# A change to a kernel

A Trainium2 kernel in raw Bass. Each change is traced through the code before it is run; then its result is given, and at the end why.

## The inputs

From the reference program:

~~~python
D_MODEL = 1024
BATCH = 1
SEQ = 2048
DEPTH = 2
DEC_BATCH = 8
DEC_SEQ = 4
PAST_LEN = 2048
PAGE_SIZE = 128
A_HEADS = 8
A_KV_HEADS = 2
A_GROUP = A_HEADS // A_KV_HEADS
A_HEAD_DIM = 64
WINDOW = 128
A_ROT_DIM = A_HEAD_DIM // 4
ROPE_THETA_A = 500000.0
B_HEADS = 4
B_DK = 128
B_DV = 128
RET_CHUNK = 128
ROPE_THETA_B = 10000.0
EPS = 1e-6
A_WIDTH = A_HEADS * A_HEAD_DIM
A_KV_WIDTH = A_KV_HEADS * A_HEAD_DIM
B_QK_WIDTH = B_HEADS * B_DK
B_V_WIDTH = B_HEADS * B_DV
MIX_WIDTH = A_WIDTH + B_V_WIDTH
SPLITS = (A_WIDTH, A_KV_WIDTH, A_KV_WIDTH, A_WIDTH, B_QK_WIDTH, B_QK_WIDTH, B_V_WIDTH, B_V_WIDTH)
IN_WIDTH = A_WIDTH + 2 * A_KV_WIDTH + A_WIDTH + 2 * B_QK_WIDTH + 2 * B_V_WIDTH
kernel_name = 'hymba_swa_sink_retention_step'
_drawn_inputs = setup_inputs
def setup_inputs(seed: int = 0) -> dict:
    key = jax.random.key(seed)
    ks = jax.random.split(key, 11)
    w_buf = min(WINDOW, PAST_LEN)
    f32 = jnp.float32
    return {
        'x_prompt': jax.random.normal(ks[0], (BATCH, SEQ, D_MODEL), f32),
        'x_sample': jax.random.normal(ks[1], (DEC_BATCH, DEC_SEQ, D_MODEL), f32),
        'cache_swa_k': jax.random.normal(ks[2], (DEPTH, DEC_BATCH, w_buf, A_KV_HEADS, A_HEAD_DIM), f32),
        'cache_swa_v': jax.random.normal(ks[3], (DEPTH, DEC_BATCH, w_buf, A_KV_HEADS, A_HEAD_DIM), f32),
        'state_ret': 0.5 * jax.random.normal(ks[4], (DEPTH, DEC_BATCH, B_HEADS, B_DK, B_DV), f32),
        'w_in': jax.random.normal(ks[5], (DEPTH, D_MODEL, IN_WIDTH), f32) * (D_MODEL ** -0.5),
        'w_out': jax.random.normal(ks[6], (DEPTH, MIX_WIDTH, D_MODEL), f32) * (MIX_WIDTH ** -0.5),
        'norm_g': 1.0 + 0.02 * jax.random.normal(ks[7], (DEPTH, D_MODEL), f32),
        'q_norm_g': 1.0 + 0.02 * jax.random.normal(ks[8], (DEPTH, A_HEAD_DIM), f32),
        'k_norm_g': 1.0 + 0.02 * jax.random.normal(ks[9], (DEPTH, A_HEAD_DIM), f32),
        'sinks': 0.5 * jax.random.normal(ks[10], (DEPTH, A_HEADS), f32),
    }
def setup_inputs(seed=0):
    import zlib
    import numpy as np
    out = dict(_drawn_inputs(seed))
    spreads = {}
    factors = {'q_norm_g': 8.0, 'sinks': 47.389}
    for name, (base, spread) in spreads.items():
        noise = np.random.default_rng([zlib.crc32(name.encode()), seed]).standard_normal(out[name].shape)
        drawn = base * np.exp(spread * noise) if base else spread * noise
        out[name] = jnp.asarray(drawn.astype(out[name].dtype))
    for name, factor in factors.items():
        out[name] = (out[name] * factor).astype(out[name].dtype)
    return out
~~~

## The kernel

This version passes the check below. Parts that the changes do not touch are left out, as marked.

~~~python
import concourse.bass as bass
from concourse import mybir
from contextlib import ExitStack
F32 = mybir.dt.float32
F16 = mybir.dt.float16
BF16 = mybir.dt.bfloat16
I32 = mybir.dt.int32
U16 = mybir.dt.uint16
ALU = mybir.AluOpType
ACT = mybir.ActivationFunctionType
AX = mybir.AxisListType
D_MODEL, SEQ, DEPTH, DEC_BATCH, DEC_SEQ, PAST = 1024, 2048, 2, 8, 4, 2048
A_HEADS, A_KV, A_DIM, WINDOW = 8, 2, 64, 128
A_GROUP = A_HEADS // A_KV
ROT = A_DIM // 4
B_HEADS, DK, DV = 4, 128, 128
EPS = 1e-6
P = 128
KT = D_MODEL // P
TILES = SEQ // P
STEPS = TILES + 1
NS = DEC_BATCH * DEC_SEQ
ROWS = SEQ + NS
# ... lines 24 to 27 left out
N_B = 4 * 2 * DK
N_O = D_MODEL
SHIFT = 512
H_SCALE = 2.0 ** 10
# ... lines 32 to 56 left out
def constants():
# ... lines 58 to 62 left out
    for name, theta, half in (("a", 500000.0, ROT // 2), ("b", 10000.0, DK // 2)):
# ... lines 64 to 86 left out
    cols = np.zeros((P, 32))
# ... lines 88 to 90 left out
    for h in range(B_HEADS):
# ... lines 92 to 97 left out
        for o, x in ((12, qs * qs / DV), (16, qs), (20, ks)):
            cols[:, o + h] = np.tile(x, P // NS)
# ... lines 100 to 103 left out
class Step:
    def __init__(self, c, i=0, at=0):
        self.v, self.half, self.par = c + 2 * i, c // 2 + i, c % 2
        self.fixed = isinstance(i, int)
        self.sample = self.fixed and c == at
        self.first = self.fixed and c == (1 if at == 0 else 0)
        self.rows = NS if self.sample else P
        self.tile = self.v - 1 if not self.fixed or c > at else c
        self.col = SEQ if self.sample else self.tile * P
        self.c, self.i, self.at = c, i, at
    def __add__(self, d):
        return Step(self.c + d, self.i, self.at)
# ... lines 116 to 122 stand in the diff
    return Step(c, i, SAMPLE_AT)
class Chain:
    def __init__(self, eng, sem, links, times):
        self.eng, self.sem, self.links, self.base, self.n = eng, sem, links, times * links, 0
    def __call__(self, ins):
        self.n += 1
        ins.then_inc(self.sem, 1)
# ... lines 130 to 139 stand in the diff
    with ExitStack() as ctx:
        def sb(name, shape, dt=F32):
            return ctx.enter_context(nc.sbuf_tensor(name, shape, dt))
        def sem(name):
            return ctx.enter_context(nc.semaphore(name))
        hT = sb("hT", [P, 2, KT, ROWS], F16)
        w_a = sb("w_a", [P, SHIFT + KT * N_A])
        w_b = sb("w_b", [P, SHIFT + KT * N_B])
        land = sb("land", [P, 2, 2 * A_W + 2 * KV_W])
        mix = sb("mix", [P, 2, A_W])
        r1 = sb("r1", [P, 4096])
        r2 = sb("r2", [P, 4384])
# ... lines 152 to 155 left out
        t_cols, eye = sb("t_cols", [P, 32]), sb("eye", [P, P])
# ... lines 157 to 167 left out
        cs = {k: sb(f"cs_{k}", [P, 8]) for k in ("A", "B0", "B1", "O")}
        ss, rs, rt = sb("ss", [P, 10]), sb("rs", [P, 2, 10]), sb("rt", [P, 10])
# ... lines 170 to 176 stand in the diff
        knew = r1[:, 3072:3072 + 2 * NS].rearrange("p (g n) -> p g n", g=2)
        stS = r1[:, 0:2048].rearrange("p (h b v) -> p h b v", h=2, b=DEC_BATCH)
# ... lines 179 to 182 left out
        xt_ = r1[:, 2048:4096].rearrange("p (b n) -> p b n", b=2)
# ... lines 184 to 193 left out
        osq = r2[:, 640:896]
        state = r2[:, 896:1152]
# ... lines 196 to 204 stand in the diff
        xh = land[:, 1, 0:1024].bitcast(F16).rearrange("p (e n) -> p e n", e=2)
        xjunk = land[:, 0, 0:1024]
        PA, PB, TK, S0, S1, X0, X1, OB = (
            ctx.enter_context(nc.psum_tensor(n, [P, 512], F32))
# ... lines 209 to 215 stand in the diff
        w_max, w_all, w_sc, qk_ld = sem("w_max"), sem("w_allreduced"), sem("w_scales"), sem("qk_gains_loaded")
        w_hi, w_lo = sem("w_hi"), sem("w_lo")
        a_qk, a_tk, a_te = sem("a_qk_ready"), sem("a_transposed"), sem("a_transposes_out")
        s_ct, s_ce = sem("cached_keys_transposed"), sem("cached_keys_out")
        qk_hi, qk_lo = sem("qk_hi"), sem("qk_lo")
        a_s, a_sm, a_ex = sem("a_scores"), sem("a_masked"), sem("a_probs")
        a_pt, a_po, a_pv, a_mx = sem("a_probsT"), sem("a_probsT_out"), sem("a_pv"), sem("a_mixed")
        a_pl = sem("a_probsT_lo")
        b_qk, b_tk, b_te = sem("b_qk_ready"), sem("b_transposed"), sem("b_transposes_out")
        b_st, b_dm, b_o = sem("b_scoresT"), sem("b_decayed"), sem("b_out")
        b_su, b_sq, b_mx, b_vb = sem("b_state"), sem("b_squares"), sem("b_mixed"), sem("b_vbd")
        mix_out = (sem("mix_out0"), sem("mix_out1"))
        kv_out, st_out, sts_out = sem("kv_out"), sem("state_out"), sem("sample_state_out")
        kvs_out, kc_out = sem("kv_sample_out"), sem("cache_shift_out")
        ckv_ld, sts_ld = sem("cache_loaded"), sem("sample_state_loaded")
        mx_ld, x_ld = (sem("mixed_loaded0"), sem("mixed_loaded1")), (sem("x_loaded0"), sem("x_loaded1"))
        y_out = (sem("y_out0"), sem("y_out1"))
# ... lines 233 to 240 stand in the diff
        ch_ams, ch_bo, ch_om = sem("chain_a_mix_sample"), sem("chain_b_out"), sem("chain_o_scale")
        ch_ou, ch_p, ch_h = sem("chain_o_unscale"), sem("chain_prologue"), sem("chain_h")
        ch_l, ch_asp = sem("chain_layer"), sem("chain_a_softmax_prompt")
        ch_g, ch_v, ch_sr = sem("chain_gains"), sem("chain_v"), sem("chain_sample_rope")
# ... lines 245 to 253 left out
            return (L * 2 + hb(ph)) * STEPS + s.v
        def hn(L, s):
# ... lines 256 to 265 stand in the diff
            return mT[s.par if s.fixed and s.c < SAMPLE_AT else 1 - s.par]
        def mh_of(s):
# ... lines 268 to 275 stand in the diff
            return (s.par + 1) % 2 if ph == "B0" else s.par
        def mix_count(ph, L, s):
            p = lpar(ph, s)
            return L * MIX_OUT[p] + MIX_OUT0[ph][p] + s.half + 1
        def piece(ph, L, s, p):
            if s.sample:
                return L * PIECES + PIECE0[ph] + 2 * s.at
            n = 3 if ph == "A" else 2
            if s.fixed and s.c < s.at:
                return L * PIECES + PIECE0[ph] + s.c * n + p
            return L * PIECES + PIECE0[ph] + 1 - n + s.v * n + p
# ... lines 287 to 293 left out
            return PP[PIECE0[ph] % 2][j * NS:(j + 1) * NS, :]
        def apiece(ph, L, s, p):
# ... lines 296 to 301 stand in the diff
            return SLOT[kind][:, :].bitcast(F16)[:, run(o, n)]
        def raw(kind, k, c=None):
# ... lines 304 to 306 left out
        def wparts(L, kind, k=KT, c=0):
            before = sum(W_CHUNKS[b] for b in BLOCKS[:BLOCKS.index(kind)])
            return L * sum(W_CHUNKS.values()) + before + k * len(CH[kind]) + c
        def hcols(s):
            return slice(s.col, s.col + s.rows) if s.fixed else bass.ds(s.col, P)
        def alone(eng, semaphore, value):
            eng.wait_ge(semaphore, value)
            eng.sem_inc(alone_count, 1)
        win = w_in.rearrange("l (k p) n -> l p k n", p=P)
        wout = w_out.rearrange("l (k p) n -> l p k n", p=P)
        def load_weights(eng, kind, layer):
            def cols(k, c0, n):
# ... lines 319 to 339 left out
        def _(pe):
            def proj(ph, L, s, p, k0, k1):
# ... lines 342 to 344 left out
                if k0 == 0:
                    pe.wait_ge(dve_piece, j)
# ... lines 347 to 353 stand in the diff
                            lhs = mT_of(s)[:, part * KT + k, 0:s.rows]
                        else:
# ... lines 356 to 362 left out
            def proj_sample(ph, L):
                s = Step(0) if ph == "A" else mid(SAMPLE_AT)
                j0 = piece(ph, L, s, 0)
                pe.wait_ge(dve_piece, j0 + 1 if ph == "A" else j0)
# ... lines 367 to 373 stand in the diff
                        if ph == "A":
                            cols = [w16(ph, k, c, wpart) for c in range(3)]
                        else:
                            cols = [w16(ph, k, c, wpart)[:, o:o + 256] for c in range(2) for o in (0, 256)]
# ... lines 378 to 489 left out
            def b_OS(ph, L, s):
# ... lines 491 to 512 left out
                for h in range(2):
# ... lines 514 to 518 left out
                    else:
# ... lines 520 to 535 stand in the diff
                        proj(ph, L, s, p, half * KT // 2, (half + 1) * KT // 2)
                        for work in f[2 * p + half]:
# ... lines 538 to 576 left out
            def b_work(ph, L, s):
# ... lines 578 to 594 stand in the diff
                a_step(L, Step(2), a_work(L, Step(2)))
                with pe.Fori(0, (STEPS - 3) // 2) as i:
# ... lines 597 to 632 left out
                pe.wait_ge(w_lo, wparts(L, "O"))
                step2("O", L, T0, [[lambda: b_ST("B1", L, F)], [lambda: b_OS("B1", L, F)], [], []])
                step2("O", L, T1, none)
                proj_sample("O", L)
# ... lines 637 to 643 stand in the diff
        def _(v):
            V = nc.vector
            def rsqrt(ch, x, y, t):
                ch(V.tensor_scalar(y.bitcast(I32), x.bitcast(I32), 1, None, ALU.logical_shift_right))
                V.tensor_scalar(x, x, -0.5, None, ALU.mult)
                ch(V.tensor_scalar(y.bitcast(I32), y.bitcast(I32), -1.0, MAGIC, ALU.mult, ALU.add))
                for _ in range(NEWTON):
                    ch(V.tensor_tensor(t, y, y, ALU.mult))
                    ch(V.tensor_tensor(t, t, x, ALU.mult))
                    ch(V.scalar_tensor_tensor(out=y, in0=t, scalar=1.5, in1=y, op0=ALU.add, op1=ALU.mult))
# ... lines 654 to 660 left out
            def w_absmax(L, kind, k):
                v.wait_ge(w_ld[k // 4], 64 * (wn(L, kind) + 3 + 2 * L))
                last = V.tensor_reduce(w_mx[:, k:k + 1], raw(kind, k), AX.X, ALU.max, apply_absolute_value=True)
                if k == KT - 1:
                    last.then_inc(ch_wm, 1)
            def w_top(L, kind):
                n = 2 * wn(L, kind)
                v.wait_ge(ch_wm, n + 1)
                V.tensor_tensor(w_mx[:, :], w_mx[:, :], ones[:, :] if kind == "O" else g_cur[:, :],
                                ALU.mult).then_inc(ch_wm, 1)
                v.wait_ge(ch_wm, n + 2)
                V.tensor_reduce(w_m1[:, :], w_mx[:, :], AX.X, ALU.max,
                                apply_absolute_value=True).then_inc(w_max, 1)
            def w_low(L, kind, k, c):
                v.wait_ge(w_hi, wparts(L, kind, k, c) + 1)
                V.scalar_tensor_tensor(out=w16(kind, k, c, 1), in0=raw(kind, k, c), scalar=w_gs[:, run(k, 1)],
                                       in1=w16(kind, k, c, 0), op0=ALU.mult, op1=ALU.subtract).then_inc(w_lo, 1)
            def w_scale(L, kind):
                ch = Chain(v, ch_ws, 4, wn(L, kind))
                v.wait_ge(w_all, wn(L, kind) + 1)
                ch(V.tensor_scalar(w_q[:, :], w_am[:, :], TOP, TINY, ALU.mult, ALU.max))
                ch(V.reciprocal(w_s[:, :], w_q[:, :]))
                V.tensor_scalar(w_gs[:, :], ones[:, :] if kind == "O" else g_cur[:, :], w_s[:, 0:1], None,
                                ALU.mult).then_inc(w_sc, 1)
                c = cs[kind]
                ch(V.tensor_scalar(c[:, 0:1], w_q[:, :], 1.0 if kind == "O" else 1.0 / H_SCALE, None, ALU.mult))
                if kind == "A":
                    V.tensor_scalar(c[:, 2:3], w_s[:, :], H_SCALE * V_DOWN, None, ALU.mult)
                    V.tensor_scalar(c[:, 3:4], c[:, 0:1], c[:, 0:1], 0.5 / (V_DOWN * P_TOP), ALU.mult, ALU.mult)
                if kind[0] == "B":
                    h = 2 * hb(kind)
                    V.tensor_scalar(c[:, 2:4], t_cols[:, 8 + h:10 + h], c[:, 0:1], None, ALU.mult)
                    V.tensor_scalar(c[:, 4:6], t_cols[:, 20 + h:22 + h], c[:, 0:1], None, ALU.mult)
                V.tensor_scalar(c[:, 1:2], c[:, 0:1], 0.5, None, ALU.mult).then_inc(ch_ws, 1)
                ch.end(1)
                alone(v, ch_ws, (wn(L, kind) + 1) * ch.links)
            def w_gain(layer):
                src = g_all[:, layer, :] if isinstance(layer, int) else \
                    g_all[:, bass.ds(layer, 1), :].rearrange("p o k -> p (o k)")
                return V.tensor_copy(g_cur[:, :], src)
# ... lines 701 to 708 stand in the diff
                last = V.scalar_tensor_tensor(out=q, in0=src, scalar=cs["A"][0:r, 0:1], in1=g, op0=ALU.mult,
                                              op1=ALU.mult)
                if not s.sample:
                    last.then_inc(dve_piece, 1)
# ... lines 713 to 722 left out
                last = V.scalar_tensor_tensor(out=k, in0=src, scalar=cs["A"][0:r, 0:1], in1=g, op0=ALU.mult,
                                              op1=ALU.mult)
# ... lines 725 to 732 left out
            def a_rotate(L, s, ch):
# ... lines 734 to 739 left out
                n, half = A_HEADS + A_KV, ROT // 2
# ... lines 741 to 945 left out
                ch(V.tensor_scalar(mdd[0:r, b:b + 1], mqq[0:r, b:b + 1], cs["O"][0:r, 0:1], None, ALU.mult))
                ch.end()
            def o_mlo(L, s):
                r, b, m = s.rows, s.par, mh_of(s)
                v.wait_ge(o_hi, L * STEPS + s.v + 1)
                V.scalar_tensor_tensor(out=m[0:r, 1, :], in0=mxt[0:r, b, :], scalar=minv[0:r, b:b + 1],
# ... lines 952 to 967 stand in the diff
                if p == 0:
                    v.wait_ge(x_ld[b], 16 * (L * (9 - b) + s.half + 1))
                if s.sample:
                    for j in range(2 * p, 2 * p + 2):
                        x = xt_[0:r, b, j * 256:(j + 1) * 256]
                        last = V.scalar_tensor_tensor(out=x, in0=quarter("O", j)[:, 0:256], scalar=mdd[0:r, b:b + 1],
                                                      in1=x, op0=ALU.mult, op1=ALU.add)
                    if p == 1:
                        last.then_inc(dve_piece, 1)
                    return
                x = xt_[0:r, b, p * 512:(p + 1) * 512]
                V.scalar_tensor_tensor(out=x, in0=bank("O", s, p)[0:r, :], scalar=mdd[0:r, b:b + 1], in1=x,
                                       op0=ALU.mult, op1=ALU.add).then_inc(dve_piece, 1)
            def h_rstd(L, s):
                r, b = s.rows, s.par
                ch = Chain(v, ch_h, 1 + RSQRT1_LINKS, L * STEPS + s.v)
                v.wait_ge(h_sq, hn(L, s) + 1)
                ch(V.tensor_scalar(xms[0:r, 0:1], xss[0:r, 0:1], 1.0 / D_MODEL, EPS, ALU.mult, ALU.add))
                y = xy[0:r, b:b + 1]
# ... lines 987 to 1001 stand in the diff
            V.memset(r2[:, :], 0.0).then_inc(init, 1)
            v.wait_ge(init, 1)
            v.wait_ge(id_ld, ID_LOADS * 16)
            V.memset(kT_hi[:, :, :], 0.0)
# ... lines 1006 to 1031 stand in the diff
                by_batch = sk_all[:, bass.ds(L, 1), :].rearrange("p o (g b h) -> p (o b) g h", g=A_KV, h=2)
                V.tensor_copy(sk[:, :].rearrange("p (b g h) -> p b g h", g=A_KV, h=2), by_batch)
# ... lines 1034 to 1214 left out
                o_step(F)
                o_add(L, F, 1)
# ... lines 1217 to 1223 stand in the diff
        def _(act):
            A = nc.scalar
            def w_high(L, kind, k, c):
                act.wait_ge(w_sc, wn(L, kind) + 1)
                done = wparts(L, kind, k, c)
                if not isinstance(done, int) or done > 0:
                    act.wait_ge(w_lo, done)
                A.activation(w16(kind, k, c, 0), raw(kind, k, c), ACT.Copy,
                             scale=w_gs[:, run(k, 1)]).then_inc(w_hi, 1)
            def a_q(L, s):
                r = s.rows
                act.wait_ge(pe_piece, piece("A", L, s, 0) + 1)
                if s.first:
                    act.wait_ge(a_qk, L * STEPS + 1)
                A.activation(sq[0:r, 0:A_W], bank("A", s, 0)[0:r, :], ACT.Square,
                             scale=cs["A"][0:r, 0:1]).then_inc(act_piece, 1)
# ... lines 1240 to 1247 stand in the diff
                src = quarter("A", 1) if s.sample else bank("A", s, 1)
                if s.sample:
                    c = c[NS:2 * NS, :]
                A.activation(sq[0:r, A_W:A_W + KV_W], src[0:r, 0:KV_W], ACT.Square, scale=c[0:r, 0:1])
                A.activation(land[0:r, b, A_W + KV_W:A_W + 2 * KV_W], src[0:r, KV_W:2 * KV_W], ACT.Copy,
                             scale=c[0:r, 0:1]).then_inc(act_piece, 1)
            def a_tanh(L, s):
                r = s.rows
                act.wait_ge(pe_piece, piece("A", L, s, 2) + 1)
                src, c = (quarter("A", 2), cs["A"][2 * NS:3 * NS, :]) if s.sample else (bank("A", s, 2), cs["A"])
                A.activation(land[0:r, s.par, A_W + 2 * KV_W:], src[0:r, :], ACT.Tanh,
                             scale=c[0:r, 1:2]).then_inc(act_piece, 1)
# ... lines 1260 to 1301 left out
            def b_vg(ph, L, s):
# ... lines 1303 to 1306 left out
                if s.sample:
# ... lines 1308 to 1312 left out
                    A.activation(land[0:r, b, 768:1024], quarter(ph, 3)[:, 0:256], ACT.Tanh,
                                 scale=c[q3, 1:2]).then_inc(act_piece, 1)
# ... lines 1315 to 1317 left out
                for h in range(2):
                    A.activation(vd[0:r, b, h * P:(h + 1) * P], src[0:r, h * P:(h + 1) * P], ACT.Copy,
                                 scale=c[0:r, 2 + h:3 + h])
                A.activation(land[0:r, b, 768:1024], src[0:r, 256:512], ACT.Tanh,
                             scale=c[0:r, 1:2]).then_inc(act_piece, 1)
# ... lines 1323 to 1333 left out
            def b_squares(ph, L, s):
                r = s.rows
                act.wait_ge(b_o, bn(ph, L, s) + 1)
                for h in range(2):
                    last = A.activation(osq[0:r, h * P:(h + 1) * P], OB[0:r, h * P:(h + 1) * P], ACT.Square,
                                        accum_out=oss[0:r, h:h + 1])
                last.then_inc(b_sq, 1)
            def o_mhi(L, s):
# ... lines 1342 to 1345 left out
                elif not (s.fixed and s.c == 0):
                    act.wait_ge(o_tm[b], mt_count(L, s))
# ... lines 1348 to 1397 stand in the diff
                    late = old and not (s - 2).sample
                    if old and not late:
# ... lines 1400 to 1499 left out
                    o_step(mid(CVO + k), None if last else k)
                o_step(F)
# ... lines 1502 to 1508 stand in the diff
        def _(pool):
            G = nc.gpsimd
            def share_max(L, kind):
                alone(pool, w_max, wn(L, kind) + 1)
                G.partition_all_reduce(w_am[:, :], w_m1[:, :], P, bass.bass_isa.ReduceOp.max).then_inc(w_all, 1)
# ... lines 1514 to 1518 left out
            def layer(L, last):
# ... lines 1520 to 1528 stand in the diff
        def _(sp):
            def xs(s, prompt, sample):
                return sample if s.sample else (
                    prompt[s.col:s.col + P, :] if s.fixed else prompt[bass.ds(s.col, P), :])
            def load_x(L, s, prompt, sample):
                sp.dma_start(xt_[0:s.rows, s.par, :], xs(s, prompt, sample)).then_inc(x_ld[s.par], 16)
# ... lines 1535 to 1545 left out
            def load_mixed(L, s):
# ... lines 1547 to 1553 left out
                sp.dma_start(mxt[0:s.rows, p, :], mixed[mixed_rows(s), :]).then_inc(mx_ld[p], 16)
            def load_states(ph, L):
                for h in range(2):
                    src = state_ret[bass.ds(L, 1), :, 2 * hb(ph) + h, :, :].rearrange("o b k v -> k (o b) v")
# ... lines 1558 to 1565 stand in the diff
                    sp.dma_start(qk_g[:, c, :], src[one, :].broadcast_to([P, A_DIM])).then_inc(qk_ld, 16)
            sp.dma_start(eye[:, :], ident).then_inc(id_ld, 16)
# ... lines 1568 to 1580 stand in the diff
            for l in range(DEPTH):
                loads.append((sk_all[:, l, :], sinks[l:l + 1, :].broadcast_to([P, A_HEADS])))
                for h in range(A_HEADS):
                    g, q = h // A_GROUP, h % A_GROUP
                    loads.append((sks_all[q * NS:(q + 1) * NS, l, g:g + 1],
                                  sinks[l:l + 1, h:h + 1].broadcast_to([NS, 1])))
# ... lines 1587 to 1608 stand in the diff
                    return x[bass.ds(L, 1)]
# ... lines 1610 to 1621 left out
                for o, c0 in ((nk_p, A_W), (nv_p, A_W + KV_W)):
                    sp.dma_start(at(o).rearrange("o n w g d -> (o n w) (g d)"),
                                 land[:, E.par, c0:c0 + KV_W]).then_inc(kv_out, 16)
# ... lines 1625 to 1628 left out
                def mixed_T(s):
# ... lines 1630 to 1634 left out
                    alone(sp, o_lo, L * STEPS + s.v + 1)
# ... lines 1636 to 1644 stand in the diff
                    for h in range(2):
                        sp.wait_ge(b_su, bn(ph, L, S) + 1)
                        dst = at(nst_s)[:, :, 2 * hb(ph) + h, :, :].rearrange("o b k v -> k (o b) v")
                        sp.dma_start(dst, stS[:, h, :, :]).then_inc(sts_out, 16)
# ... lines 1649 to 1700 left out
                    o_step(mid(c))
# ... lines 1702 to 1708 stand in the diff
            sp.wait_ge(kvs_out, DEPTH * 256)
            sp.wait_ge(st_out, 64 + DEPTH * 64)
            sp.wait_ge(sts_out, DEPTH * 64)
            sp.wait_ge(kv_out, DEPTH * 32)
            for p in range(2):
                sp.wait_ge(y_out[p], 16 * DEPTH * (9 - p))
                sp.wait_ge(mix_out[p], 16 + 16 * DEPTH * MIX_OUT[p])
# ... lines 1716 to 1742 left out
~~~

## The check

Each version is built for the chip and then run in the instruction-level simulator with its race detector on. The run must end, and the outputs must be finite and agree with the reference within bounds. A version can fail by a data race, a semaphore race, a deadlock, NaN or inf, wrong values, a read of memory that it has not written, or a refusal by the build. The simulator fills memory that was never written with NaN and refuses most reads of bytes that still belong to an earlier tile.

## Change 1, to the kernel above

~~~diff
--- before.py
+++ after.py
@@ -116,7 +116,8 @@
     def __sub__(self, d):
         return Step(self.c - d, self.i, self.at)
 SAMPLE_AT = 2
-PRO_K = ((0, 1), (2, 3), (4, 5), (6,), (7,))
+RING = 6
+GROUPS = ((0, 1), (1, 2), (3, 4), (7, 4), (11, 4), (15, 2))
 CV0 = 7
 CVO = 8
 def mid(c, i=0):
@@ -130,10 +131,6 @@
         self.eng.wait_ge(self.sem, self.base + self.n)
     def end(self, unwaited=0):
         assert self.n + unwaited == self.links, (self.n, self.links)
-def early(c, i=0):
-    s = Step(c, 2 * i)
-    s.ring, s.turn = c % 4, c // 4 + i
-    return s
 def trunk(nc, x_prompt, x_sample, cache_k, cache_v, state_ret, w_in, w_out, norm_g, q_g, k_g, sinks,
           rope_ap, rope_as, rope_bp, rope_bs, mask_a, mask_s, decay, decay_s, cols, ident,
           y_p, y_s, nk_p, nv_p, nst_p, nk_s, nv_s, nst_s, mixed):
@@ -170,7 +167,8 @@
         mr, nm, sd, es, rsum, rr = (sb(n, [P, 2, A_GROUP]) for n in ("mr", "nm", "sd", "es", "rsum", "rr"))
         oss, oms, oy, ot = (sb(n, [P, 2]) for n in ("oss", "oms", "oy", "ot"))
         mq, mqq, minv, mdd = sb("mq", [P, 1]), sb("mqq", [P, 2]), sb("minv", [P, 2]), sb("mdd", [P, 2])
-        xss, xms, xy, xt = (sb(n, [P, m]) for n, m in (("xss", 2), ("xms", 2), ("xy", 4), ("xt", 2)))
+        pss, pms, py, pt = (sb(n, [P, 8]) for n in ("pss", "pms", "py", "pt"))
+        xss, xms, xy, xt = (sb(n, [P, m]) for n, m in (("xss", 2), ("xms", 2), ("xy", 2), ("xt", 2)))
         ck = r1[:, 0:1024].rearrange("p (b c) -> p b c", c=KV_W)
         cv = r1[:, 1024:2048].rearrange("p (b c) -> p b c", c=KV_W)
         kts = r1[:, 2048:3072]
@@ -196,9 +194,9 @@
         stm = r2[:, 1152:1408]
         vbd = r2[:, 2176:2176 + 2048].rearrange("p (h b v) -> p h b v", h=2, b=DEC_BATCH)
         xn = r2[:, 288:1312]
-        x4 = r1[:, 0:4096].rearrange("p (q n) -> p q n", q=4)
-        xn2 = r2[:, 3360:4384]
-        xsq = r2[:, 1824:2848]
+        px = w_b[:, 0:RING * 1024].rearrange("p (q n) -> p q n", q=RING)
+        ph = w_b[:, RING * 1024:(RING + 2) * 1024].bitcast(F16).rearrange("p (b e n) -> p b e n", b=2, e=2)
+        pjunk = w_b[:, (RING + 2) * 1024:].bitcast(BF16)
         mT = tuple(r2[:, o:o + 1024].bitcast(F16).rearrange("p (e n) -> p e n", e=2 * KT) for o in (2336, 1312))
         mTs = r2[:, 0:256].bitcast(F16).rearrange("p (e n) -> p e n", e=2 * KT)
         mh = tuple(r2[:, o:o + 1024].bitcast(F16).rearrange("p (e n) -> p e n", e=2) for o in (3360, 288))
@@ -209,7 +207,7 @@
             for n in ("PA", "PB", "TK", "S0", "S1", "X0", "X1", "OB"))
         PP, SS, XX = (PA, PB), (S0, S1), (X0, X1)
         id_ld, c_ld, xy_cp = sem("identity_gains_loaded"), sem("tables_loaded"), sem("x_copied")
-        x4_ld = tuple(sem(f"prologue_x_loaded{q}") for q in range(4))
+        px_ld = tuple(sem(f"prologue_x_loaded{q}") for q in range(RING))
         init = sem("memsets_done")
         pe_piece, act_piece, dve_piece = sem("pe_piece"), sem("act_piece"), sem("dve_piece")
         w_ld = (sem("w_loaded_lo"), sem("w_loaded_hi"))
@@ -233,8 +231,8 @@
         o_sc, o_hi, o_lo = (sem(n) for n in ("o_scale", "o_hi", "o_lo"))
         o_tm = (sem("mixedT_landed0"), sem("mixedT_landed1"))
         x_hi, x_lo = sem("x_hi"), sem("x_lo")
-        h_sq, h_rs, h_xn, h_t, h_hi, h_lo = (sem(n) for n in (
-            "h_squares", "h_rstd", "h_normed", "h_transposed", "h_hi", "h_lo"))
+        h_sq, h_rs = sem("h_squares"), sem("h_rstd")
+        h_in = (sem("h_landed0"), sem("h_landed1"))
         alone_count = sem("alone_count")
         ch_wm, ch_ws = sem("chain_w_max"), sem("chain_w_scale")
         ch_an, ch_asm, ch_amx = sem("chain_a_norm"), sem("chain_a_softmax"), sem("chain_a_mix")
@@ -256,10 +254,6 @@
             return (L + 1) * STEPS + s.v
         def tn(L, s):
             return L * TILES + s.v - 1
-        def pro(L):
-            return isinstance(L, int) and L < 0
-        def h_banks(s):
-            return XX if s.par else (TK, S0)
         def mT_of(s):
             if s.sample:
                 return mTs
@@ -268,8 +262,11 @@
             return mh[0 if s.fixed and s.c < SAMPLE_AT else s.par]
         def mt_count(L, s):
             return 16 * (L * (9 - s.par) + s.half)
-        def xn_of(s):
-            return xn if s.par else xn2
+        def h_count(L, s):
+            return 16 * ((L + 1) * (9 - s.par) + s.half + 1)
+        def all_h(eng, L):
+            for p in range(2):
+                eng.wait_ge(h_in[p], 16 * (L + 2) * (9 - p))
         def wn(L, kind):
             return L * 4 + BLOCKS.index(kind)
         def lpar(ph, s):
@@ -296,6 +293,9 @@
             return L * APIECES + APIECE0[ph] + (s.v * 3 + p if ph == "A" else s.v)
         def run(o, n):
             return slice(o, o + n) if isinstance(o, int) else bass.ds(o, n)
+        def p_col(n):
+            j = max(j for j in range(len(GROUPS)) if GROUPS[j][0] <= n)
+            return 4 - 4 * (j % 2) + n - GROUPS[j][0]
         def w16(kind, k, c, part):
             c0, n = CH[kind][c]
             o = (k * WIDTH[kind] + c0) * 2 + part * n
@@ -347,7 +347,9 @@
                     if ph == "O" and p == 0:
                         pe.wait_ge(o_tm[s.par], mt_count(L, s) + 16)
                     if ph == "A" and p == 0:
-                        pe.wait_ge(h_lo, 16 * (L * STEPS + s.v + 1))
+                        if s.first:
+                            pe.wait_ge(h_in[0], h_count(L - 1, Step(0)))
+                        pe.wait_ge(h_in[s.par], h_count(L - 1, s))
                 for k in range(k0, k1):
                     for part, wpart in ((0, 0), (0, 1), (1, 0)):
                         if ph == "O":
@@ -367,7 +369,7 @@
                 if ph == "O":
                     pe.wait_ge(o_tm[s.par], mt_count(L, s) + 16)
                 if ph == "A":
-                    pe.wait_ge(h_lo, 16 * (L * STEPS + SAMPLE_AT + 1))
+                    pe.wait_ge(h_in[0], h_count(L - 1, Step(0 if L == 0 else SAMPLE_AT)))
                 for k in range(KT):
                     for part, wpart in ((0, 0), (0, 1), (1, 0)):
                         lhs = mTs[:, part * KT + k, :] if ph == "O" else hT[:, part, k, SEQ:SEQ + NS]
@@ -520,16 +522,6 @@
                         last = nc.tensor.matmul(S1[:, h * P:(h + 1) * P], k, vd[:, b, h * P:(h + 1) * P],
                                                 start=True, stop=True)
                 last.then_inc(b_o, 1)
-            def tr8(src, banks, r):
-                for k in range(KT):
-                    last = nc.tensor.transpose(banks[k // 4][:, (k % 4) * P:(k % 4) * P + r],
-                                               src[0:r, k * P:(k + 1) * P], eye[0:r, 0:r])
-                return last
-            def h_T(s):
-                if not (s.fixed and s.c < 2):
-                    pe.wait_ge(h_lo, 16 * (s.v - 1))
-                alone(pe, h_xn, s.v + 1)
-                tr8(xn_of(s), h_banks(s), s.rows).then_inc(h_t, 1)
             def step2(ph, L, s, f):
                 for p in range(2):
                     for half in range(2):
@@ -578,17 +570,9 @@
                 return [[lambda: b_T(ph, L, s - 1)], [lambda: b_ST(ph, L, s - 1)],
                         [lambda: b_OS(ph, L, s - 1)], []]
             pe.wait_ge(id_ld, ID_LOADS * 16)
-            for c in range(2):
-                h_T(Step(c))
-            with pe.Fori(0, (STEPS - 3) // 2) as i:
-                h_T(Step(2, i))
-                h_T(Step(3, i))
-            h_T(Step(STEPS - 1))
             def layer(L, last):
                 E, F = Step(STEPS - 1), mid(STEPS - 1)
                 T0, T1, S, T2 = (mid(c) for c in range(4))
-                if not last:
-                    pe.wait_ge(h_lo, 16 * (L + 1) * STEPS)
                 pe.wait_ge(w_lo, wparts(L, "A"))
                 proj_sample("A", L)
                 a_step(L, Step(1), a_work(L, Step(1), False))
@@ -637,7 +621,7 @@
                 with pe.Fori(0, (STEPS - 3) // 2) as i:
                     for c in (3, 4):
                         step2("O", L, mid(c, i), none)
-            with pe.Fori(0, DEPTH - 1) as L:
+            for L in range(DEPTH - 1):
                 layer(L, False)
             layer(DEPTH - 1, True)
         @block.vector
@@ -701,8 +685,8 @@
             def a_land_q(L, s):
                 r, b = s.rows, s.par
                 v.wait_ge(act_piece, apiece("A", L, s, 0) + 1)
-                if s.first:
-                    v.wait_ge(h_lo, 16 * (L + 1) * STEPS)
+                if s.first and L > 0:
+                    all_h(v, L - 1)
                 q = land[0:r, b, 0:A_W].rearrange("p (h d) -> p h d", d=A_DIM)
                 src = bank("A", s, 0)[0:r, 0:A_W].rearrange("p (h d) -> p h d", d=A_DIM)
                 g = qk_g[0:r, 0, :].unsqueeze(1).broadcast_to([r, A_HEADS, A_DIM])
@@ -952,16 +936,9 @@
                                        in1=m[0:r, 0, :], op0=ALU.mult, op1=ALU.subtract).then_inc(o_lo, 1)
             def x_low(L, s):
                 r, b = s.rows, s.par
-                v.wait_ge(x_hi, L * STEPS + s.v + 1)
+                v.wait_ge(x_hi, hn(L, s) + 1)
                 V.scalar_tensor_tensor(out=xh[0:r, 1, :], in0=xt_[0:r, b, :], scalar=xy[0:r, b:b + 1],
                                        in1=xh[0:r, 0, :], op0=ALU.mult, op1=ALU.subtract).then_inc(x_lo, 1)
-            def h_lo_part(s):
-                for q, bk in enumerate(h_banks(s)):
-                    v.wait_ge(h_hi, 2 * s.v + q + 1)
-                    src = bk[:, :].rearrange("p (k t) -> p k t", t=P)[:, :, 0:s.rows]
-                    last = V.tensor_tensor(hT[:, 1, 4 * q:4 * q + 4, hcols(s)], src,
-                                           hT[:, 0, 4 * q:4 * q + 4, hcols(s)], ALU.subtract)
-                last.then_inc(h_lo, 16)
             def o_add(L, s, p):
                 r, b = s.rows, s.par
                 v.wait_ge(pe_piece, piece("O", L, s, p) + 1)
@@ -987,15 +964,22 @@
                 rsqrt1(ch, xms[0:r, 0:1], y, xt[0:r, 0:1])
                 V.tensor_scalar(y, y, H_SCALE, None, ALU.mult).then_inc(h_rs, 1)
                 ch.end()
-            def h_rstd_pair(j):
-                r, cols = (NS, slice(0, 1)) if j == 0 else (P, slice(0, 2))
+            def p_rstd(j):
+                n, g = GROUPS[j]
+                r, cols = (NS if n == 0 else P), slice(4 - 4 * (j % 2), 4 - 4 * (j % 2) + g)
                 ch = Chain(v, ch_p, 1 + RSQRT_LINKS, j)
-                v.wait_ge(h_sq, 2 * j + 1)
-                ch(V.tensor_scalar(xms[0:r, cols], xss[0:r, cols], 1.0 / D_MODEL, EPS, ALU.mult, ALU.add))
-                y = xy[0:r, 2 * (j % 2) + cols.start:2 * (j % 2) + cols.stop]
-                rsqrt(ch, xms[0:r, cols], y, xt[0:r, cols])
-                V.tensor_scalar(y, y, H_SCALE, None, ALU.mult).then_inc(h_rs, 1 if j == 0 else 2)
+                v.wait_ge(h_sq, n + g)
+                if j > 1:
+                    v.wait_ge(x_lo, GROUPS[j - 1][0])
+                ch(V.tensor_scalar(pms[0:r, cols], pss[0:r, cols], 1.0 / D_MODEL, EPS, ALU.mult, ALU.add))
+                rsqrt(ch, pms[0:r, cols], py[0:r, cols], pt[0:r, cols])
+                V.tensor_scalar(py[0:r, cols], py[0:r, cols], H_SCALE, None, ALU.mult).then_inc(h_rs, g)
                 ch.end()
+            def p_low(n):
+                r, c = (NS if n == 0 else P), p_col(n)
+                v.wait_ge(x_hi, n + 1)
+                V.scalar_tensor_tensor(out=ph[0:r, n % 2, 1, :], in0=px[0:r, n % RING, :], scalar=py[0:r, c:c + 1],
+                                       in1=ph[0:r, n % 2, 0, :], op0=ALU.mult, op1=ALU.subtract).then_inc(x_lo, 1)
             E = Step(STEPS - 1)
             v.sem_inc(dve_piece, 1)
             V.memset(ones[:, :], 1.0)
@@ -1006,26 +990,40 @@
             V.memset(kT_lo[:, :, :], 0.0)
             w_gain(0).then_inc(ch_l, 1)
             v.wait_ge(ch_l, 1)
-            PAIRS = TILES // 2
-            h_rstd_pair(0)
-            h_rstd_pair(1)
-            for j in range(1, PAIRS + 1):
-                if j < PAIRS:
-                    h_rstd_pair(j + 1)
-                if j == 3:
-                    w_scale(0, "A")
-                h_lo_part(Step(2 * j - 2))
-                h_lo_part(Step(2 * j - 1))
-                if j in (1, 2):
-                    for q in range(4 * j - 4, 4 * j):
-                        w_absmax(0, "A", q)
-                if j == 2:
-                    w_top(0, "A")
-                if j > 3:
-                    for q in PRO_K[j - 4]:
-                        for c in range(3):
-                            w_low(0, "A", q, c)
-            h_lo_part(E)
+            p_rstd(0)
+            p_rstd(1)
+            p_low(0)
+            for q in range(4):
+                w_absmax(0, "A", q)
+            p_low(1)
+            p_low(2)
+            p_rstd(2)
+            for q in range(4, KT):
+                w_absmax(0, "A", q)
+            w_top(0, "A")
+            p_low(3)
+            p_low(4)
+            w_scale(0, "A")
+            for q in range(KT):
+                w_low(0, "A", q, 0)
+                if q in (0, 2, 3):
+                    p_low({0: 5, 2: 7, 3: 9}[q])
+                if q == 4:
+                    p_rstd(4)
+                if q == 6:
+                    p_low(14)
+                w_low(0, "A", q, 1)
+                if q == 5:
+                    p_low(12)
+                w_low(0, "A", q, 2)
+                if q in (0, 2, 3, 4, 5):
+                    p_low({0: 6, 2: 8, 3: 10, 4: 11, 5: 13}[q])
+                if q == 1:
+                    p_rstd(3)
+                if q == 6:
+                    p_rstd(5)
+            p_low(15)
+            p_low(16)
             v.wait_ge(c_ld, CONST_LOADS * 16)
             def layer(L, last):
                 v.wait_ge(qk_ld, 32 * (L + 1))
@@ -1217,7 +1215,7 @@
                 if not last:
                     h_rstd(L, F)
                     x_low(L, F)
-            with v.Fori(0, DEPTH - 1) as L:
+            for L in range(DEPTH - 1):
                 layer(L, False)
             layer(DEPTH - 1, True)
         @block.scalar
@@ -1240,8 +1238,8 @@
             def a_kv(L, s):
                 r, b, c = s.rows, s.par, cs["A"]
                 act.wait_ge(pe_piece, piece("A", L, s, 1) + 1)
-                if s.first:
-                    act.wait_ge(h_lo, 16 * (L + 1) * STEPS)
+                if s.first and L > 0:
+                    all_h(act, L - 1)
                 if s.fixed and s.c == 2:
                     act.wait_ge(kvs_out, (L + 1) * 256)
                     act.wait_ge(a_pv, 2 * L * STEPS + 2)
@@ -1348,50 +1346,65 @@
                 A.activation(mh_of(s)[0:r, 0, :], mxt[0:r, b, :], ACT.Copy, scale=minv[0:r, b:b + 1]).then_inc(o_hi, 1)
             def h_squares(L, s):
                 r = s.rows
-                if pro(L):
-                    act.wait_ge(x4_ld[s.ring], 16 * (s.turn + 1))
-                    x, out, col = x4[0:r, s.ring, :], xsq, 0 if s.par or s.sample else 1
-                    if not s.sample:
-                        act.wait_ge(h_sq, s.v)
-                else:
-                    act.wait_ge(dve_piece, piece("O", L, s, 1) + 2)
-                    x, out, col = xt_[0:r, s.par, :], xjunk, 0
-                A.activation(out[0:r, :], x, ACT.Square, accum_out=xss[0:r, col:col + 1]).then_inc(h_sq, 1)
-            def h_norm(s):
-                r, x, col = s.rows, x4[0:s.rows, s.ring, :], 0 if s.sample else (2, 3, 0, 1)[(s.c - 1) % 4]
-                if not (s.fixed and s.c < 2):
-                    act.wait_ge(h_t, s.v - 1)
-                act.wait_ge(h_rs, s.v + 1)
-                A.activation(xn_of(s)[0:r, :], x, ACT.Copy, scale=xy[0:r, col:col + 1]).then_inc(h_xn, 1)
-            def h_hi_part(s):
-                act.wait_ge(h_t, s.v + 1)
-                for q, bk in enumerate(h_banks(s)):
-                    src = bk[:, :].rearrange("p (k t) -> p k t", t=P)[:, :, 0:s.rows]
-                    A.activation(hT[:, 0, 4 * q:4 * q + 4, hcols(s)], src, ACT.Copy).then_inc(h_hi, 1)
+                act.wait_ge(dve_piece, piece("O", L, s, 1) + 2)
+                A.activation(xjunk[0:r, :], xt_[0:r, s.par, :], ACT.Square,
+                             accum_out=xss[0:r, 0:1]).then_inc(h_sq, 1)
+            def p_squares(n):
+                r, c, j = (NS if n == 0 else P), p_col(n), [g for g, _ in GROUPS].index(n) if (
+                    n in [g for g, _ in GROUPS]) else 0
+                act.wait_ge(px_ld[n % RING], 16 * (n // RING + 1))
+                if n > 0:
+                    act.wait_ge(h_sq, n)
+                if j > 1:
+                    act.wait_ge(h_rs, GROUPS[j - 1][0])
+                A.activation(pjunk[0:r, :], px[0:r, n % RING, :], ACT.Square,
+                             accum_out=pss[0:r, c:c + 1]).then_inc(h_sq, 1)
+            def p_high(n):
+                r, c = (NS if n == 0 else P), p_col(n)
+                act.wait_ge(h_rs, n + 1)
+                if n > 1:
+                    act.wait_ge(h_in[n % 2], 16 * (n // 2))
+                A.activation(ph[0:r, n % 2, 0, :], px[0:r, n % RING, :], ACT.Copy,
+                             scale=py[0:r, c:c + 1]).then_inc(x_hi, 1)
             def x_high(L, s):
                 r, b = s.rows, s.par
                 act.wait_ge(h_rs, hn(L, s) + 1)
-                act.wait_ge(h_lo, 16 * hn(L, s))
+                if not (s.fixed and s.c == 0):
+                    act.wait_ge(h_in[1 - s.par], h_count(L, s - 1))
                 A.activation(xh[0:r, 0, :], xt_[0:r, b, :], ACT.Copy, scale=xy[0:r, b:b + 1]).then_inc(x_hi, 1)
             E = Step(STEPS - 1)
             act.wait_ge(init, 1)
-            h_squares(-1, early(0))
-            h_norm(early(0))
-            h_squares(-1, early(1))
-            h_squares(-1, early(2))
-            for j in range(1, TILES // 2 + 1):
-                h_norm(early(2 * j - 1))
-                if j < TILES // 2:
-                    h_squares(-1, early(2 * j + 1))
-                    h_squares(-1, early(2 * j + 2))
-                h_hi_part(early(2 * j - 2))
-                h_norm(early(2 * j))
-                h_hi_part(early(2 * j - 1))
-                if j > 3:
-                    for q in PRO_K[j - 4]:
-                        for c in range(3):
-                            w_high(0, "A", q, c)
-            h_hi_part(E)
+            for n in range(3):
+                p_squares(n)
+            p_high(0)
+            p_squares(3)
+            p_high(1)
+            p_squares(4)
+            p_high(2)
+            p_squares(5)
+            p_squares(6)
+            p_high(3)
+            p_high(4)
+            for q in range(KT):
+                if q in (0, 4):
+                    p_squares({0: 7, 4: 13}[q])
+                if q in (2, 3, 5, 6):
+                    p_high({2: 7, 3: 9, 5: 12, 6: 14}[q])
+                w_high(0, "A", q, 0)
+                if q in (1, 4):
+                    p_squares({1: 9, 4: 14}[q])
+                if q in (0, 2, 3, 5):
+                    p_high({0: 5, 2: 8, 3: 10, 5: 13}[q])
+                if q == 6:
+                    p_squares(16)
+                w_high(0, "A", q, 1)
+                if q in (0, 1, 2, 3, 5):
+                    p_squares({0: 8, 1: 10, 2: 11, 3: 12, 5: 15}[q])
+                w_high(0, "A", q, 2)
+                if q in (0, 4):
+                    p_high({0: 6, 4: 11}[q])
+            p_high(15)
+            p_high(16)
             def layer(L, last):
                 def a_step(s, k=None):
                     tail, old = not s.sample, not (s.fixed and s.c < 2)
@@ -1502,7 +1515,7 @@
                 if not last:
                     h_squares(L, F)
                     x_high(L, F)
-            with act.Fori(0, DEPTH - 1) as L:
+            for L in range(DEPTH - 1):
                 layer(L, False)
             layer(DEPTH - 1, True)
         @block.gpsimd
@@ -1520,9 +1533,11 @@
                 for kind, after in (("B0", "A"), ("B1", "B0"), ("O", "B1"), ("A", "O"))[:3 if last else 4]:
                     nl = L + 1 if kind == "A" else L
                     pool.wait_ge(dve_piece, L * PIECES + PIECE0[after] + (3 if kind == 'A' else 1))
+                    if kind == "B0" and L == 0:
+                        all_h(pool, -1)
                     load_weights(G, kind, nl)
                     share_max(nl, kind)
-            with pool.Fori(0, DEPTH - 1) as L:
+            for L in range(DEPTH - 1):
                 layer(L, False)
             layer(DEPTH - 1, True)
         @block.sync
@@ -1558,8 +1573,18 @@
                     sp.dma_start(stS[:, h, :, :], src).then_inc(sts_ld, 16)
             xp, ys = x_prompt[0], y_p[0]
             xsm, ysm = x_sample.rearrange("b t d -> (b t) d"), y_s.rearrange("b t d -> (b t) d")
-            def load_early(s):
-                sp.dma_start(x4[0:s.rows, s.ring, :], xs(s, xp, xsm)).then_inc(x4_ld[s.ring], 16)
+            def load_px(n):
+                s = Step(n)
+                sp.dma_start(px[0:s.rows, n % RING, :], xs(s, xp, xsm)).then_inc(px_ld[n % RING], 16)
+            def p_T(n):
+                s = Step(n)
+                sp.wait_ge(x_lo, n + 1)
+                sp.dma_start_transpose(hT[:, :, :, hcols(s)].rearrange("p e k t -> p (e k) t"),
+                                       ph[0:s.rows, n % 2, :, :].rearrange("p e n -> p (e n)")
+                                       ).then_inc(h_in[n % 2], 16)
+            def load_caches(L):
+                for dst, src in ((ck, cache_k), (cv, cache_v)):
+                    sp.dma_start(dst, src[bass.ds(L, 1)].rearrange("o b w g d -> w (o b) (g d)")).then_inc(ckv_ld, 16)
             def load_gains(layer):
                 one = slice(layer, layer + 1) if isinstance(layer, int) else bass.ds(layer, 1)
                 for c, src in enumerate((q_g, k_g)):
@@ -1568,13 +1593,8 @@
             with nc.allow_non_contiguous_dma(reason="small gains"):
                 for l in range(DEPTH):
                     sp.dma_start(g_all[:, l, :], norm_g[l].rearrange("(k p) -> p k", p=P)).then_inc(id_ld, 16)
-            for c in range(4):
-                load_early(early(c))
-            def next_early(s):
-                sp.wait_ge(h_xn, s.v - 3)
-                load_early(s)
-            for c in range(4, 8):
-                next_early(early(c))
+            for n in range(RING):
+                load_px(n)
             loads = [(t_cols[:, :], cols), (t_rap[:, :, :, :], rope_ap), (t_ras[:, :, :], rope_as),
                      (t_rbp[:, :, :, :], rope_bp), (t_rbs[:, :, :], rope_bs), (t_ma[:, :, :], mask_a),
                      (t_ms[:, :], mask_s), (t_dec[:, :, :], decay), (t_decs[:, :, :], decay_s)]
@@ -1587,22 +1607,20 @@
             assert len(loads) == CONST_LOADS
             with nc.allow_non_contiguous_dma(reason="small gains and sinks"):
                 load_gains(0)
-                each = -(-len(loads) // (STEPS - 8))
-                for c in range(8, STEPS):
-                    next_early(early(c))
-                    for dst, src in loads[(c - 8) * each:(c - 7) * each]:
+                each = -(-len(loads) // (STEPS - 6))
+                for n in range(STEPS):
+                    p_T(n)
+                    if n + RING < STEPS:
+                        load_px(n + RING)
+                    for dst, src in loads[max(n - 5, 0) * each:max(n - 4, 0) * each]:
                         sp.dma_start(dst, src).then_inc(c_ld, 16)
+            load_caches(0)
             sp.dma_start(ys, xp).then_inc(xy_cp, 16)
             sp.dma_start(ysm, xsm).then_inc(xy_cp, 16)
             for o, i in ((nk_s, cache_k), (nv_s, cache_v)):
                 for l in range(DEPTH):
                     sp.dma_start(o[l, :, 0:WINDOW - DEC_SEQ].rearrange("b w g d -> b (w g d)"),
                                  i[l, :, DEC_SEQ:WINDOW].rearrange("b w g d -> b (w g d)")).then_inc(kc_out, 16)
-            def load_caches(L):
-                for dst, src in ((ck, cache_k), (cv, cache_v)):
-                    sp.dma_start(dst, src[bass.ds(L, 1)].rearrange("o b w g d -> w (o b) (g d)")).then_inc(ckv_ld, 16)
-            sp.wait_ge(h_lo, 16 * STEPS)
-            load_caches(0)
             E = Step(STEPS - 1)
             def layer(L, last):
                 def at(x):
@@ -1636,9 +1654,10 @@
                     sp.dma_start_transpose(mT_of(s), mh_of(s)[0:s.rows, :, :].rearrange("p e n -> p (e n)")
                                            ).then_inc(o_tm[s.par], 16)
                 def h_T(s):
-                    alone(sp, x_lo, L * STEPS + s.v + 1)
+                    alone(sp, x_lo, hn(L, s) + 1)
                     sp.dma_start_transpose(hT[:, :, :, hcols(s)].rearrange("p e k t -> p (e k) t"),
-                                           xh[0:s.rows, :, :].rearrange("p e n -> p (e n)")).then_inc(h_lo, 16)
+                                           xh[0:s.rows, :, :].rearrange("p e n -> p (e n)")
+                                           ).then_inc(h_in[s.par], 16)
                 for ph in ("B0", "B1"):
                     store_mix(ph, L, T0)
                     store_mix(ph, L, T1)
@@ -1702,7 +1721,7 @@
                 store_y(F)
                 alone(sp, y_out[0], 16 * (L + 1) * 9)
                 alone(sp, y_out[1], 16 * (L + 1) * 8)
-            with sp.Fori(0, DEPTH - 1) as L:
+            for L in range(DEPTH - 1):
                 layer(L, False)
             layer(DEPTH - 1, True)
             sp.wait_ge(kc_out, 2 * DEPTH * 16)
~~~

### Trace

1. The hunks in order.
 - Constants: `RING`, `GROUPS` replace `PRO_K`; `early` goes.
 - SBUF: `pss, pms, py, pt` of 8 columns; `xy` shrinks to 2; `x4`, `xn2`, `xsq` go; `px`, `ph`, `pjunk` are views of `w_b`.
 - Semaphores: `px_ld` (6) for `x4_ld` (4); `h_xn, h_t, h_hi, h_lo` go; `h_in` (2) comes. The total is unchanged.
 - Helpers `h_count`, `all_h`, `p_col`; `pro`, `h_banks`, `xn_of` go.
 - PE: A waits move to `h_in`; the fp32 transposes and the layer-start wait go; the layer loop becomes a Python loop.
 - DVE: waits in `a_land_q` and `x_low`; `p_rstd`, `p_low` and a new prologue order.
 - ACT: `a_kv`, `h_squares`, `p_squares`, `p_high`, `x_high` and a new order.
 - Pool: `all_h(pool, -1)` before the first B0 load.
 - SP: `load_px`, `p_T`, table loads, an earlier `load_caches(0)`, and `h_T` on `h_in`.

2. Shapes. `w_b` holds 512 + 8*1024 = 8704 words. `px` takes 0..6143, `ph` 6144..8191 (4096 F16, as 2x2x1024), and `pjunk` 8192..8703, which is 1024 BF16. Nothing overlaps. All are SBUF operands of ACT, DVE and DMA. The transpose source is 2-byte, with 32 or 128 partitions and 2048 columns; the destination matches the form of the passing `h_T`. The Trainium skill asks for 2-byte data, a multiple of 16 partitions and an SBUF destination from an HWDGE queue, which hold. SBUF growth is about 120 bytes per partition; the total cannot be formed.

3. Columns. `p_col` gives 4 for n=0; 0,1 for 1,2; 4..7 for 3..6; 0..3 for 7..10; 4..7 for 11..14; 0,1 for 15,16. Can `pss` be overwritten early? The first n of group j waits `h_rs >= GROUPS[j-1][0]`: n=3 waits 1, n=7 waits 3, n=11 waits 7, n=15 waits 11, each the total through group j-2. Can `py` be overwritten early? `p_rstd(j)` waits `x_lo >= GROUPS[j-1][0]`, and `p_low` follows `p_high` by `x_hi`, so both readers are finished. Closed.

4. Rings. `p_high(n)` waits `h_in[n % 2] >= 16*(n // 2)`: n=2 and 3 wait 16, n=16 waits 128. Each means the transpose of n-2 has landed, so one `ph` half is free and only one transpose per semaphore is in flight, avoiding mixed counts. `load_px(n+6)` follows `p_T(n)`, which waits `x_lo >= n+1`; that follows the square, the high and the low reads of slot n. `px_ld` counts 16, 32, 48 match `n // RING + 1`.

5. Does the interleaving lock up? `w_high` of chunk m waits `w_lo >= m`, and `w_low` waits `w_hi >= m+1`, so ACT and DVE alternate.
 - Start: ACT squares 0,1,2, high 0, square 3, high 1, square 4, high 2, squares 5,6, high 3,4. DVE: rstd 0, rstd 1 (`h_sq >= 3`), low 0, low 1, low 2, rstd 2 (`h_sq >= 7`). Square 6 needs only low 0 through `p_T(0)`. High 3 needs rstd 2 and low 1. Low 3 and 4 then precede `w_scale`, which opens `w_sc`.
 - q=0: square 7, H0, high 5, H1, square 8, H2, high 6 against L0, low 5, L1, L2, low 6. Every wait looks backward.
 - q=1: squares 9 and 10 precede H2; DVE runs rstd 3 (`h_sq >= 11`) after L2. High 7 at q=2 needs that rstd. Met.
 - q=4: square 13, H0, square 14, then H1. DVE after L0 runs rstd 4 (`h_sq >= 15`) before L1; square 14 needs `p_T(8)`, and low 8 ended at q=2. Met. High 11 needs `h_rs >= 12`, met.
 - q=5: high 12, H0, high 13, H1, square 15, H2; low 12 follows L1, low 13 follows L2. High 13 needs `p_T(11)`; low 11 ended q=4.
 - q=6: high 14 needs `p_T(12)`, low 12 done. Square 16 precedes H1, and rstd 5 (`h_sq >= 17`) follows L2. The tail is 15, 16 on both engines.
 The order of highs and lows is 0..16 without a skip. No cycle.

6. The pool. Can B0 weights land in `w_b` while it still holds the prologue? `all_h(pool, -1)` waits 144 on `h_in[0]` and 128 on `h_in[1]`: nine even and eight odd transposes. Those follow all lows, highs and squares, hence also the `pjunk` writes. The slot map is left out; an A read of `w_b` is not shown. Closed for B0.

7. PE waits in layer 0. `h_count(-1, Step(0))` is 16; Step(1) gives 16 on `h_in[1]`, Step(2) 32 on `h_in[0]`, Step(16) 144. These are exactly the transposes n.

8. PE waits in layer 1, where production order differs: mid(0)=tile 0, mid(1)=tile 1, mid(2)=sample, mid(3)=tile 2. Does Step(1) (tile 0) wait for the right parity? `proj_sample` waits `h_in[0] >= 16*(9+1+1) = 176`, the third even one, hence the sample and tile 0. Step(1) repeats 160 on `h_in[0]` and takes 144 on `h_in[1]`, tile 1. Step(2) reads tile 1, already awaited; Step(3) waits 160 on `h_in[1]`, tile 2. Closed by `proj_sample`'s wait, which the extra `s.first` wait repeats.

9. `xh` reuse: `x_high` waits `h_in[1-s.par] >= h_count(L, s-1)`; for c=16 that is 16*(8+7+1)=256, right. For c=0 there is no earlier transpose reading `xh` in layer 0, and the last layer makes none. In layer 1 `a_land_q` and `a_kv` call `all_h(…, 0)`, 288 and 256, before `land[:, 1]`, which holds `xh`, is rewritten. In layer 0 `land` is untouched by the prologue, so dropping the wait is harmless.

10. Offsets. `x_hi` and `x_lo` now start 17 higher; `x_low` and `h_T` use `hn(L, s) + 1`, which is 18 at L=0, v=0. `h_sq` and `h_rs` already used `hn` and still count 17 in the prologue.

11. Removed waits. `load_caches(0)` writes `r1[:, 0:2048]`, formerly `x4`; no printed prologue line touches `r1` now. The table slices run from n=5 (0:each) to n=16, twelve slices against nine needed. SP is the only transposing queue shown, so the corruption between two streams that the Trainium skill describes does not arise.

12. In the Python loop L=0 is an integer. Some waits are `wait_ge(…, 0)`; these pass at once. `bass.ds(L, 1)` already served L as an integer in the last layer.

13. Forecast: no fault stands. The riskiest new access is the B0 weight load over `px` and `ph` in `w_b`, closed by `all_h(pool, -1)`; next is layer 1's tile 0, closed by `proj_sample`'s wait for 176 on `h_in[0]`. Left-out lines keep some doubt. A pass is expected.

Verdict before the run: it passes the check (chance of passing: 83 in 100).

### Result

The version passed the check. It also gave the right result on a Trainium2 chip.

## Why change 1 passed

A near version failed with a data race:

~~~text
RaceCondition: Single-core race (core 0)
WRITE(w_b) without proper synchronization with prior op WRITE(w_b) which is Activation instruction #1, but this WRITE is only synchronized with Activation instructions through #0.
Prior Instruction I-13922 : ACT Activation wait:S[prologue_x_loaded0]>=16 out=[dt.bfloat16@w_b_set+16384:[[17408, 32], [1, 1024]], dt.float32@pss_set+4:[[8, 32], [1, 1]]] in=[dt.float32@w_b_set:[[8704, 32], [1, 1024]], 0, 1, 0] func=ActivationFunctionType.Square  update:S[h_squares]++1
[cut]
~~~

From that version to this one:

~~~diff
--- before.py
+++ after.py
@@ -1354,4 +1354,6 @@
                     n in [g for g, _ in GROUPS]) else 0
                 act.wait_ge(px_ld[n % RING], 16 * (n // RING + 1))
+                if n > 0:
+                    act.wait_ge(h_sq, n)
                 if j > 1:
                     act.wait_ge(h_rs, GROUPS[j - 1][0])
~~~

The easiest place to break is `pjunk`. All 17 prologue squares write it: 1024 BF16 columns at the end of `w_b`, all on ScalarE, some back to back (0, 1, 2 and 5, 6) and most with highs or weight parts between. The line that keeps this right is `act.wait_ge(h_sq, n)` under `if n > 0`. Each square increments `h_sq` once, so the count n means squares 0 to n-1 have completed before square n writes.

The near version lacked exactly those two lines. The prior instruction its message prints waits `S[prologue_x_loaded0]>=16`, reads `w_b` at offset 0 on 32 partitions, and writes BF16 at element 16384 (word 8192) with its sum at `pss` column 4. That is `p_squares(0)`. The later writer is cut off; likely `p_squares(1)`.

The rule comes from the message and the two added lines: a second write to the same bytes on ScalarE needs a wait that covers the first, or an explicit drain between them, here "only synchronized with Activation instructions through #0". The Trainium skill calls ScalarE's queue strict FIFO, yet the checker still asks for the wait. No printed line reads `pjunk`, so harm on a chip is doubtful; no chip run of the near version is shown. The removed code protected `xsq` in the same way, with `act.wait_ge(h_sq, s.v)`.

Reloads of `px`, reuse of `ph` and the B0 load are ordered by `x_lo`, `h_in` and `all_h(pool, -1)`.

The trace in hindsight. Steps 4 to 8 carried the forecast: ring reuse, the ScalarE and VectorE order, the B0 load and layer 1's counts all recount correctly apart from two phrases. No step asked whether successive squares may overwrite `pjunk`; step 6 mentions those writes only against the weight load, and step 13 ranks other accesses as riskiest. The outcome was reached without the deciding line.

Step 5 is false in "Square 6 needs only low 0": it also waits `h_sq` at 6, the very line at issue. Step 8 is false in "the third even one": 176 is 16 times 11, nine prologue transposes plus two, so the second even one of layer 0.

The pass settles, for the checker, the slot map left open in step 6 and the zero-valued waits assumed in step 12.

To carry over. When a change moves repeated scratch writes on ScalarE into a new buffer, check that a wait or an explicit drain orders each write after the one before it, even though both are on one engine and even if nothing reads the scratch, because the race detector asks for that order.
